# A change to a kernel

A Trainium2 kernel in raw Bass. Each change is traced through the code before it is run; then its result is given, and at the end why.

## The inputs

From the reference program:

~~~python
D_MODEL = 1024
BATCH = 1
SEQ = 256
DEPTH = 2
N_META = 16
N_HEADS = 16
N_KV_HEADS = 4
HEAD_DIM = 64
GROUP = N_HEADS // N_KV_HEADS
WINDOW = 128
BLOCK = 128
ATTN_SCALE = 1.0 / math.sqrt(HEAD_DIM)
Q_DIM = N_HEADS * HEAD_DIM
KV_DIM = N_KV_HEADS * HEAD_DIM
QKV_DIM = Q_DIM + 2 * KV_DIM
NEG_INF = -1e30
NUM_BUCKETS = 32
MAX_EXACT = NUM_BUCKETS // 2
MAX_DISTANCE = 128
RWKV_HEAD = 64
RWKV_HEADS = D_MODEL // RWKV_HEAD
D_DECAY_LORA = 64
D_AAA_LORA = 64
D_GATE_LORA = 160
GN_EPS = 64e-5
D_FF = int(round(8 * D_MODEL / 3 / 256)) * 256
N_EXPERTS = 8
TOP_K = 2
D_FF_EXPERT = 7 * D_MODEL // 2
ALPHA = (2 * DEPTH) ** 0.25
BETA = (8 * DEPTH) ** -0.25
LN_EPS = 1e-5
N_ATTN = (DEPTH + 1) // 2
N_RWKV = DEPTH // 2
kernel_name = "hybrid_swa_sink_rwkv7_moe_deepnorm"
~~~

The reference program's inputs, by name, type and shape:

~~~text
x: float32 [1, 256, 1024]
meta_tokens: float32 [16, 1024]
rel_bias: float32 [32, 16]
ln_mix_g: float32 [2, 1024]
ln_mix_b: float32 [2, 1024]
ln_ffn_g: float32 [2, 1024]
ln_ffn_b: float32 [2, 1024]
attn_w_qkv: float32 [1, 1024, 1536]
attn_b_qkv: float32 [1, 1536]
attn_sinks: float32 [1, 16]
attn_w_o: float32 [1, 1024, 1024]
rwkv_mu: float32 [1, 6, 1024]
rwkv_w0: float32 [1, 1024]
rwkv_w1: float32 [1, 1024, 64]
rwkv_w2: float32 [1, 64, 1024]
rwkv_a0: float32 [1, 1024]
rwkv_a1: float32 [1, 1024, 64]
rwkv_a2: float32 [1, 64, 1024]
rwkv_g1: float32 [1, 1024, 160]
rwkv_g2: float32 [1, 160, 1024]
rwkv_k_k: float32 [1, 1024]
rwkv_k_a: float32 [1, 1024]
rwkv_r_k: float32 [1, 16, 64]
rwkv_w_rkv: float32 [1, 3, 1024, 1024]
rwkv_lnx_g: float32 [1, 1024]
rwkv_lnx_b: float32 [1, 1024]
rwkv_w_o: float32 [1, 1024, 1024]
ffn_w_gu: float32 [1, 1024, 5632]
ffn_w_down: float32 [1, 2816, 1024]
moe_router: float32 [1, 1024, 8]
moe_w_gu: float32 [1, 8, 1024, 7168]
moe_w_down: float32 [1, 8, 3584, 1024]
~~~

## The kernel

This version passes the check below. Parts that the changes do not touch are left out, as marked.

~~~python
from contextlib import ExitStack
import numpy as np
import concourse.bass as bass
from concourse import mybir
from concourse.alu_op_type import AluOpType as ALU
F32, I32 = mybir.dt.float32, mybir.dt.int32
F32R = mybir.dt.float32r
ACT = mybir.ActivationFunctionType
AX = mybir.AxisListType
P = 128
D = 1024
KC = D // P
# ... lines 13 to 16 left out
D_FF, D_FFE, EXPERTS = 2816, 3584, 8
# ... lines 18 to 104 left out
GROUPS = D_FFE // (QUADS * PIECE)
KT = PIECE // 32
OUT_PIECE = D // QUADS
BIG = 2 * QUADS * PIECE
PH = KC // 2
BIG_GU = 2 * GROUPS * PH
BIG_EXPERT = BIG_GU + D_FFE * D // P // BIG
N_BIG = EXPERTS * BIG_EXPERT
BIG_SLOTS = 8
IN_RING = [2, 3, 0, 1]
IN_ARENA, IN_ROWS = 3, 1
CAP = 96
TOKENS = T - N_META
TT = TOKENS // P
# ... lines 119 to 131 left out
LAST = EXPERTS - 1
# ... lines 133 to 140 left out
def build(nc, A, OUT):
    ctx = ExitStack()
    with ctx:
        def sb(name, shape, dtype=F32):
            return ctx.enter_context(nc.sbuf_tensor(name, shape, dtype))
        def sem(name):
            return ctx.enter_context(nc.semaphore(name))
        ring = sb("ring", [P, SLOTS, TILES * P])
        h = sb("h", [P, KC, T])
        with nc.sbuf_tensor("z", [P, KC, T], F32) as z, nc.sbuf_tensor("sq", [P, KC, T], F32) as sq:
# ... lines 151 to 161 left out
        with nc.sbuf_tensor("arena", [P, ARENA], F32) as arena, nc.sbuf_tensor("spare", [P, SPARE], F32) as spare:
# ... lines 163 to 170 left out
        expert_rows = nc.dram_tensor("expert_rows", (1 + LAST * CAP, D), F32, kind="Internal").ap()
# ... lines 172 to 233 left out
        g2 = carve(17408, 2, D)
        w2a2 = carve(19584, D)
# ... lines 236 to 258 left out
        x_all = sb("x_all", [P, KC, EXPERTS * CAP])
        hid_T = sb("hid_T", [P, GROUPS, BLOCKS, PIECE])
        hn_hi = sb("hn_hi", [P, TT, D], F32R)
        hn_lo = sb("hn_lo", [P, TT, D], F32R)
        ROWS_AT = KC * EXPERTS * CAP + GROUPS * BLOCKS * PIECE
        WORK_AT = ROWS_AT + 2 * TT * D
        experts = sb("experts", [P, ARENA - WORK_AT - 4 * TILES * P])
        w_hi = sb("w_hi", [P, 2, TILES * P], F32R)
        w_lo = sb("w_lo", [P, 2, TILES * P], F32R)
        put = sb("put", [P, EXPERTS, TOKENS], F32R)
        gates_hl = sb("gates_split", [P, TT, 2, EXPERTS], F32R)
        ones = sb("ones", [P, P])
        taken = [0]
        def next_of(*shape):
            taken[0] += int(np.prod(shape))
            return carve(taken[0] - int(np.prod(shape)), *shape, memory=experts)
        hid = next_of(BLOCKS, PIECE)
        y_rows = next_of(D)
        logits_T = y_rows[0:EXPERTS, 0:TOKENS]
        router = next_of(KC, EXPERTS)
        lg = next_of(TT, EXPERTS)
        cmp_a = next_of(TT, EXPERTS, EXPERTS)
        cmp_b = next_of(TT, EXPERTS, EXPERTS)
        before = next_of(EXPERTS, EXPERTS)
        sel = next_of(TT, EXPERTS)
        ex = next_of(TT, EXPERTS)
        top = next_of(TT)
        gates = next_of(TT, EXPERTS)
        place = next_of(TT, EXPERTS)
        slot_gate = next_of(EXPERTS)
        most = next_of(1)
        row_gate = next_of(2, TT)
        row_of = next_of(2, TT)
        places = next_of(PASSES * CAP + P)
        numbers = places[:, 0:PASSES * CAP]
        tri = places[:, PASSES * CAP:PASSES * CAP + P]
        BIG_AT = ARENA - IN_ARENA * BIG
        assert WORK_AT + taken[0] <= BIG_AT and IN_ROWS * BIG <= 2 * TT * D
        ring_flat = ring[:, :, :].rearrange("p s c -> p (s c)")
        big = [ring_flat[:, BIG * i:BIG * (i + 1)] for i in IN_RING]
        big += [carve(BIG_AT + BIG * i, BIG) for i in range(IN_ARENA)] + [carve(ROWS_AT + BIG * i, BIG) for i in range(IN_ROWS)]
        BIG_FREE = [[n for n in range(SL_MOE - SLOTS, SL_MOE)
                     if BIG * i < TILES * P * (n % SLOTS + 1) and TILES * P * (n % SLOTS) < BIG * (i + 1)]
                    for i in IN_RING]
        sq_flat = sq_r[:, :, :].rearrange("p k t -> p (k t)")
        pick = sq_flat[:, 0:TT * EXPERTS * CAP].rearrange("p (t e c) -> p t e c", t=TT, e=EXPERTS)
        z_rows = z[:, :, :].rearrange("p k t -> p (k t)")[:, 0:TT * D].rearrange("p (t d) -> p t d", t=TT)
        gb = h[:, :, :].rearrange("p k t -> p (k t)")[:, 0:2 * D].rearrange("p (i d) -> p i d", i=2)
        stats, mean_var = rstd[:, 0:24].rearrange("p (t c) -> p t c", t=TT), rstd[:, 24:28].rearrange("p (t c) -> p t c", t=TT)
        off_mean, warm = rstd[:, 28:30], rstd[:, 30:31]
# ... lines 309 to 315 stand in the diff
        first_part, first_hi = [sem(f"first_slab_part{i}") for i in range(3)], sem("first_slab_quarters_rounded")
        part_hi, part_lo = sem("slab_quarters_rounded"), sem("slab_quarters_split")
        h_hi_set, h_split = sem("h_rounded"), sem("h_split")
        dense_sig, dense_gate, gu_free = sem("dense_sigmoid"), sem("dense_gate"), sem("dense_hidden")
        dense_hi, dense_split = sem("dense_hidden_rounded"), sem("dense_hidden_split")
        mix_hi_set, mix_split = sem("mix_rounded"), sem("mix_split")
        out_hi_set, out_split = sem("rwkv_out_rounded"), sem("rwkv_out_split")
        gated = sem("expert_sigmoids")
        rows_set, gate_used = sem("hidden_rows_set"), sem("gate_times_sigmoid")
        hidT_set = sem("hidden_T_set")
        big_loaded = [sem(f"expert_slab_loaded{j}") for j in range(BIG_SLOTS)]
        big_used = sem("expert_slab_multiplied")
        hn_ps, hn_hi_set, hn_split = sem("tokens_T_in_psum"), sem("tokens_T_rounded"), sem("tokens_T_split")
        x_ps, x_kept_a, x_kept_v = sem("gathered_in_psum"), sem("gathered_kept_by_scalar"), sem("gathered_kept_by_vector")
        s_early, s_const = sem("vectors_and_eye_loaded"), sem("consts_loaded")
        s_sink_cols, s_vrows = sem("sink_columns_set"), sem("value_rows_moved")
        s_attn = sem("attn_consts_loaded")
        s_h0_rest = sem("h0_rest_loaded")
        s_h0, s_bv, s_sinks = sem("h0_loaded"), sem("value_bias_loaded"), sem("sinks_loaded")
        s_lora1, s_lora2 = sem("lora_in_loaded"), sem("lora_out_loaded")
        s_router = sem("router_loaded")
        s_line_ps = sem("bias_line_in_psum")
        s_line = sem("bias_line_kept")
        s_line_out = sem("bias_line_stored")
        s_bias = [sem(f"bias{t}_loaded") for t in range(len(Q_TILES))]
        s_ones = sem("ones_row_set")
        qkv_kept = sem("qkv_kept")
        sc_ps, sc_dve = sem("scores_in_psum"), sem("scores_dve_steps")
        sc_exp, sc_norm = sem("probs_exponentiated"), sem("probs_normalised")
        nrm = sem("norm_steps")
        pT_ps, pT_kept = sem("probs_T_in_psum"), sem("probs_T_kept")
        o_ps, o_kept, o_split = sem("attn_out_in_psum"), sem("attn_out_rounded"), sem("attn_out_split")
        scattered = sem("expert_out_scattered")
        zsum = [sem(f"residual{i}_added") for i in range(4)]
        z_front = [sem(f"residual{i}_six_tiles_summed") for i in range(3)]
        ln_pe = [sem(f"ln{i}_sums") for i in range(4)]
        ln_dve = [sem(f"ln{i}_vector_steps") for i in range(4)]
        ln_act = [sem(f"ln{i}_scalar_steps") for i in range(4)]
        mixed, xx_steps = sem("mixed"), sem("shift_steps")
        rkv_kept = sem("rkv_kept")
        l1_ps, l1_kept = sem("lora_in_psum"), sem("lora_kept")
        l2_ps, l2_kept, g_kept = sem("lora_out_in_psum"), sem("lora_wa_kept"), sem("lora_g_kept")
        r_kept = sem("r_times_decay_kept")
        rk_steps, rk_set = sem("receptance_times_key"), sem("bonus_terms_set")
        pads = sem("pads_cleared")
        pre_dve, pre_act, pre_pe = sem("prep_vector_steps"), sem("prep_scalar_steps"), sem("prep_sums")
        c_dve, c_pe = sem("chunk_vector_steps"), sem("chunk_products")
        c_act, c_pool = sem("chunk_scalar_steps"), sem("chunk_gpsimd_steps")
        gn_dve, gn_act, gn_pe = sem("gn_vector_steps"), sem("gn_scalar_steps"), sem("gn_sums")
        gn_pool = sem("gn_centered_gated")
        rt_pe, rt_dve, rt_act = sem("router_products"), sem("router_vector_steps"), sem("router_scalar_steps")
        picked = sem("picks_built")
        yn_rounded, yn_split = sem("expert_out_rounded"), sem("expert_out_split")
        last_out = sem("blocks_of_last_expert_out_in_psum")
        y_moved_a, y_moved_v = sem("out_rows_moved_by_scalar"), sem("out_rows_moved_by_vector")
        slots_ps, slots_kept = sem("slot_gates_in_psum"), sem("slot_gates_kept")
        put_ps, put_kept = sem("puts_in_psum"), sem("puts_kept")
        s_out = sem("out_stored")
# ... lines 374 to 380 stand in the diff
            return ((6, 7, 5)[b], 0) if last else (6 + b // 2, OUT_PIECE * (b % 2))
        def moved(j, b, last=False):
            bank, at = out_at(b, last)
            return (y_rows[BLK * b:BLK * (b + 1), OUT_PIECE * j:OUT_PIECE * (j + 1)],
                    PS[BLK * j:BLK * (j + 1), bank, at:at + OUT_PIECE])
        block = ctx.enter_context(nc.Block())
        @block.sync
        def _(sp):
            sp.dma_start(rbias[0:33, :], A["rel_bias"]).then_inc(s_attn, 16)
            sp.dma_start(onehot[0:33, :], A["onehot"]).then_inc(s_attn, 16)
            sp.dma_start(h[:, 0:4, :], A["h0"][:, 0:4, :]).then_inc(s_h0, 16)
            sp.dma_start(h[:, 4:KC, :], A["h0"][:, 4:KC, :]).then_inc(s_h0_rest, 16)
            for i in range(4):
                sp.dma_start(quarter(ring[:, 0, :], i), quarter(A["slabs"][0, :, :], i))\
                  .then_inc(loaded[0] if i == 3 else first_part[i], 16)
            for j in range(1, SLOTS):
                if j == SL_WO:
                    for s in s_bias:
                        sp.wait_ge(s, 32)
                sp.dma_start(ring[:, j, :], A["slabs"][j, :, :]).then_inc(loaded[j], 16)
            def more_slabs(first, last, used):
                whole = -(-first // SLOTS), last // SLOTS
                for n in range(first, SLOTS * whole[0]):
                    sp.wait_ge(used, n - SLOTS + 1)
                    sp.dma_start(ring[:, n % SLOTS, :], A["slabs"][n, :, :]).then_inc(loaded[n % SLOTS], 16)
                with sp.Fori(*whole) as i:
                    for j in range(SLOTS):
                        sp.wait_ge(used, SLOTS * i + (j - SLOTS + 1))
                        sp.dma_start(ring[:, j:j + 1, :],
                                     A["slabs"][bass.ds(SLOTS * i + j, 1), :, :].rearrange("s p c -> p s c"))\
                          .then_inc(loaded[j], 16)
                for n in range(SLOTS * whole[1], last):
                    sp.wait_ge(used, n - SLOTS + 1)
                    sp.dma_start(ring[:, n % SLOTS, :], A["slabs"][n, :, :]).then_inc(loaded[n % SLOTS], 16)
            more_slabs(SLOTS, SL_MOE, slab_taken)
            def load_big(j, n):
                sp.dma_start(big[j].unsqueeze(1), A["moe"][bass.ds(n, 1), :, :].rearrange("s p c -> p s c"))\
                  .then_inc(big_loaded[j], 16)
            for j in range(len(IN_RING)):
                sp.wait_ge(slab_taken, max(BIG_FREE[j]) + 1)
                load_big(j, j)
            sp.wait_ge(slab_used, SL_MOE)
            for j in range(len(IN_RING), BIG_SLOTS - IN_ROWS):
                load_big(j, j)
            sp.wait_ge(x_ps, JOBS)
            for j in range(BIG_SLOTS - IN_ROWS, BIG_SLOTS):
                load_big(j, j)
            with sp.Fori(1, N_BIG // BIG_SLOTS) as i:
                for j in range(BIG_SLOTS):
                    sp.wait_ge(big_used, BIG_SLOTS * i + (j - BIG_SLOTS + 1))
                    load_big(j, BIG_SLOTS * i + j)
            sp.wait_ge(rt_dve, RT_FLAG)
            with sp.If(sp.value_load(flag[0:1, 0:1]) > 0):
                with sp.Fori(0, PASSES - 1) as i:
                    for j in range(BIG_SLOTS):
                        sp.wait_ge(big_used, N_BIG * i + (N_BIG + j - BIG_SLOTS + 1))
                        if j == BIG_SLOTS - IN_ROWS:
                            sp.wait_ge(x_ps, JOBS * i + 2 * JOBS)
                        load_big(j, j)
                    with sp.Fori(1, N_BIG // BIG_SLOTS) as c:
                        for j in range(BIG_SLOTS):
                            sp.wait_ge(big_used, N_BIG * i + BIG_SLOTS * c + (N_BIG + j - BIG_SLOTS + 1))
                            load_big(j, BIG_SLOTS * c + j)
            sp.dma_start(gb[:, :, :], A["last_norm"].unsqueeze(0).broadcast_to([P, 2, D])).then_inc(s_last_norm, 16)
            for c in range(4):
                t, at = last_part(c)
                sp.wait_ge(last_out_set, c + 1)
                sp.dma_start(OUT[:, t, at], z_rows[:, t, at]).then_inc(s_out, 16)
            sp.wait_ge(s_out, 16 * 4)
        @block.gpsimd
        def _(pool):
# ... lines 452 to 492 left out
            def sum_front(l):
                cols = columns_of(l)
                pool.wait_ge(zsum[l], 2)
                pool.tensor_tensor(out=sq[:, KC - 1, cols], in0=z[:, 0, cols], in1=z[:, 1, cols], op=ALU.add)\
                    .then_inc(z_front[l], 1)
                for m in range(2, FRONT):
                    pool.wait_ge(zsum[l], m + 1)
                    pool.wait_ge(z_front[l], m - 1)
                    pool.tensor_tensor(out=sq[:, KC - 1, cols], in0=sq[:, KC - 1, cols], in1=z[:, m, cols], op=ALU.add)\
# ... lines 502 to 513 left out
                n, q = tokens_of(c), c % 2
                def mask(name):
                    i = MASKS.index(name)
                    return masks[:, i:i + 1, 0:n].broadcast_to([P, KC // 2, n])
                if part == "first":
                    for g in range(2):
                        at = (slice(None), slice(4 * g, 4 * g + 4), slice(0, n))
                        pool.wait_ge(c_dve, DV["b_ra", c, 0, g])
                        pool.tensor_tensor(out=ttm[q][at], in0=ltm[q][at], in1=mask("low2T"), op=ALU.mult)\
                            .then_inc(c_pool, 1)
                    for g in range(2):
                        at = (slice(None), slice(4 * g, 4 * g + 4), slice(0, n))
                        pool.wait_ge(c_pool, PV["ttm0", c, 0, g])
                        pool.tensor_tensor(out=ttm[q][at], in0=ttm[q][at], in1=mask("eye64"), op=ALU.add)\
                            .then_inc(c_pool, 1)
                elif part == "level":
                    for g in range(2):
                        at = (slice(None), slice(4 * g, 4 * g + 4), slice(0, n))
                        if len(levels_done) >= 2:
                            pool.wait_ge(c_pe, PT[("u", *levels_done[-2], g)])
                        pool.tensor_tensor(out=otm[len(levels_done) % 2][at], in0=ltm[q][at],
                                           in1=mask(f"off{LEVELS[level[0]]}"), op=ALU.mult).then_inc(c_pool, 1)
                    levels_done.append((c, level[0]))
                elif part == "x" and c:
                    at = (slice(None), slice(None), slice(START[c], START[c] + n))
                    pool.tensor_tensor(out=z[at], in0=r_[at], in1=k_[at], op=ALU.mult).then_inc(rk_steps, 1)
                    pool.wait_ge(rk_steps, c)
                    pool.tensor_tensor(out=z[at], in0=z[at], in1=v_all("r_k", n), op=ALU.mult).then_inc(rk_set, 1)
            for m in range(KC):
                pool.wait_ge(gn_dve, GN_NORMED + m)
                pool.tensor_tensor(out=gated_y[:, m, TEXT], in0=r_[:, m, TEXT], in1=g_[:, m, TEXT], op=ALU.mult)\
                    .then_inc(gn_pool, 1)
            sum_front(2)
            pool.wait_ge(slab_used, SL_O2 + 1)
            pool.dma_start(router[:, :, :], A["router"]).then_inc(s_router, 16)
            pool.dma_start(before[:, :, :], A["before"]).then_inc(s_router, 16)
            pool.dma_start(places, A["places"][:, 0:PASSES * CAP + P]).then_inc(s_router, 16)
            pool.dma_start(ones[:, :], A["places"][:, PASSES * CAP + P:]).then_inc(s_router, 16)
            pool.wait_ge(z_front[2], FRONT - 1)
            pool.memset(y_rows[CAP:CAP + 1, :], 0.0).then_inc(no_row, 1)
            pool.wait_ge(no_row, 1)
            pool.dma_start(expert_rows[0:1, :], y_rows[CAP:CAP + 1, :]).then_inc(s_rows_out, 16)
            for e in range(LAST):
                pool.wait_ge(y_moved_a, 2 * e + 2)
                pool.wait_ge(y_moved_v, 2 * e + 2)
                pool.dma_start(expert_rows[1 + CAP * e:1 + CAP * (e + 1), :], y_rows[0:CAP, :]).then_inc(s_rows_out, 16)
# ... lines 560 to 572 stand in the diff
                def mm(out, w, x, start, stop):
                    return pe.matmul(out, x, w, start=start, stop=stop) if tokens_stay else \
                        pe.matmul(out, w, x, start=start, stop=stop)
                if whole:
                    pe.wait_ge(hi_set, n + 1)
                for i, (c, hi, lo, out, start, stop) in enumerate(pieces):
                    if before is not None:
                        before(i)
                    w = w_hi[:, b, width * c:width * (c + 1)]
                    mm(out, w, hi, start, False)
                    last = mm(out, w, lo, False, False)
                last.then_inc(hi_free, 1)
                pe.wait_ge(slab_taken, n + 1)
                for c, hi, lo, out, start, stop in pieces:
                    last = mm(out, w_lo[:, b, width * c:width * (c + 1)], hi, False, stop)
                last.then_inc(slab_used, 1)
            def linear(base, outs, chunks, x_hi, x_lo, ready, kept=None, before_out=0, cols=slice(0, T)):
                for n in range(base, base + outs * chunks // TILES):
                    tiles = [(t, *divmod((n - base) * TILES + t, chunks)) for t in range(TILES)]
                    if n == base and chunks < TILES:
                        tiles.sort(key=lambda x: (x[2], x[1]))
                    def before(i):
                        _, m, k = tiles[i]
                        if k == 0 and m == 2 and base == SL_DN:
                            pe.wait_ge(gu_free, FT + 2)
                        if k == 0 and kept is not None and m + before_out >= 8:
                            pe.wait_ge(kept, m + before_out - 7)
                        if m == 0:
                            pe.wait_ge(ready[0], ready[1](k))
                    products(n, n % 2, P, [(t, x_hi(k), x_lo(k), PS[:, m, cols], k == 0, k == chunks - 1)
                                           for t, m, k in tiles], before=before)
            def keep_clock(n, bank):
                for _ in range(n):
                    mm = pe.matmul(PS[:, bank, 0:P], same_head[:, :], ones_d[:, :], start=True, stop=True)
                return mm
            def layer_norm(l):
                cols = columns_of(l)
                n = (cols.stop - cols.start) // 4
                if l < 3:
                    pe.wait_ge(z_front[l], FRONT - 1)
                    mm = pe.matmul(PS[:, 0, cols], ones_d[:, :], sq[:, KC - 1, cols], start=True, stop=False)
                    if l == 0:
                        mm.then_inc(gu_free, 2)
                    for k in range(FRONT, KC):
                        pe.wait_ge(zsum[l], k + 1)
                        mm = pe.matmul(PS[:, 0, cols], ones_d[:, :], z[:, k, cols], start=False, stop=k == KC - 1)
                    mm.then_inc(ln_pe[l], 1)
                for k in range(KC):
                    pe.wait_ge(ln_act[l], k + 1)
                    for j in range(4):
                        mm = pe.matmul(PS[32 * j:32 * j + 32, 1, 0:n], ones_d[:, 0:32], by_group(sq[:, k, cols])[:, j, :],
# ... lines 624 to 871 left out
            def group_norm():
# ... lines 873 to 876 left out
                for m in range(KC):
                    pe.wait_ge(gn_act, m + 1)
                    for j in range(4):
                        mm = pe.matmul(PS[32 * j:32 * j + 32, 0, 0:CH], to_head[:, m, :],
                                       by_group(sq[:, m, TEXT])[:, j, :], start=m == 0, stop=m == KC - 1)
# ... lines 882 to 1081 left out
            def scatter(q, e, part):
                pe.wait_ge(yn_split, 2 * q + (part + 1 - 2 * LAST))
# ... lines 1084 to 1090 left out
            def expert(o, q, e, stored=False):
                by_block = e == LAST
# ... lines 1093 to 1099 left out
                def gate_or_up(i, w):
                    phase, bank = i // PH, 3 * (i // PH % 2)
                    if i == PH:
                        if not e:
                            pe.wait_ge(put_kept, 2 * o + 2)
                        elif not stored:
                            pe.wait_ge(zsum[3], 4 * q - (2 + 4 * LAST))
# ... lines 1107 to 1110 left out
                    for c in range(2):
                        k = 2 * (i % PH) + c
                        mm = pieces(lambda j, b: PS[quad(j), bank + b, 0:PIECE],
                                    lambda b: x_all[:, k, CAP * e + BLK * b:CAP * e + BLK * (b + 1)],
# ... lines 1115 to 1117 left out
                def down(i, w, blocks=range(BLOCKS)):
                    if i == 0 and e and 0 in blocks:
                        if stored:
                            pe.wait_ge(y_moved_a, 2 * q)
                            pe.wait_ge(y_moved_v, 2 * q)
                        else:
                            pe.wait_ge(zsum[3], 4 * q - 4 * LAST)
# ... lines 1125 to 1140 left out
                for i in range(BIG_GU if by_block else BIG_EXPERT):
                    pe.wait_ge(big_loaded[i % BIG_SLOTS], 16 * BIG_EXPERT // BIG_SLOTS * q + 16 * (i // BIG_SLOTS + 1))
                    w = big[i % BIG_SLOTS]
                    (gate_or_up(i, w) if i < BIG_GU else down(i - BIG_GU, w)).then_inc(big_used, 1)
                    if e == 0:
                        if i == BIG_SLOTS_AT:
                            gates_of_slots(o, LAST if stored else 0)
                        if i == BIG_PUT:
                            slots_to_tokens(o, LAST if stored else 0)
                    elif i == BIG_SCATTER and not stored:
                        scatter(q - 1, e - 1, 0)
                        scatter(q - 1, e - 1, 1)
                if by_block:
                    for b in range(BLOCKS):
                        for i in range(BIG_GU, BIG_EXPERT):
                            if b == 0:
                                pe.wait_ge(big_loaded[i % BIG_SLOTS],
                                           16 * BIG_EXPERT // BIG_SLOTS * q + 16 * (i // BIG_SLOTS + 1))
                            mm = down(i - BIG_GU, big[i % BIG_SLOTS], [b])
                            if i == BIG_EXPERT - 1:
                                mm.then_inc(last_out, 1)
                            elif b == BLOCKS - 1:
                                mm.then_inc(big_used, 1)
                    keep_clock(14, 0).then_inc(big_used, 1)
            gather(0)
            for e in range(EXPERTS):
                expert(0, e, e, stored=True)
            scatter(EXPERTS - 1, EXPERTS - 1, 0)
            scatter(EXPERTS - 1, EXPERTS - 1, 1)
            with pe.If(pe.value_load(flag[0:1, 0:1]) > 0):
                with pe.Fori(1, PASSES) as i:
                    tokens_to_rows(0)
                    tokens_to_rows(1)
                    pe.wait_ge(zsum[3], 4 * EXPERTS * i - 4 * LAST)
# ... lines 1175 to 1180 left out
        def _(act):
# ... lines 1182 to 1194 left out
            def layer_norm(l):
                cols = columns_of(l)
                for k in range(KC):
                    act.wait_ge(ln_dve[l], k + 1)
                    act.activation(sq[:, k, cols], z[:, k, cols], ACT.Square).then_inc(ln_act[l], 1)
# ... lines 1200 to 1378 left out
            for m in range(KC):
                act.wait_ge(gn_dve, GN_NORMED + m)
                act.activation(sq[:, m, TEXT], r_[:, m, TEXT], ACT.Square).then_inc(gn_act, 1)
            act.wait_ge(gn_dve, GN_SUM)
            act.activation(rstd[:, 0:CH], rstd[:, 0:CH], ACT.Sqrt).then_inc(gn_act, 1)
            round_slab(SL_O2 + 1)
            for k in range(KC):
                act.wait_ge(gn_dve, gn_out(k))
                act.activation(out_hi[:, k, TEXT], r_[:, k, TEXT], ACT.Copy).then_inc(out_hi_set, 1)
            for n in range(SL_O2 + 2, SL_MOE):
                round_slab(n)
            layer_norm(2)
            def round_rows(o):
                for t in range(TT):
                    act.wait_ge(hn_ps, TT * o + (t + 1))
                    act.activation(hn_hi[:, t, :].rearrange("p (b c) -> p b c", b=2), PS[:, 2 * t:2 * t + 2, :],
                                   ACT.Copy).then_inc(hn_hi_set, 1)
            def keep_gathered(o):
                for j in range(0, JOBS, 2):
                    half, k = divmod(j, KC)
                    act.wait_ge(x_ps, JOBS * o + (j + 1))
                    act.activation(x_all[:, k, HALF * half:HALF * (half + 1)], PS[:, X_BANK[j % 8], 0:HALF],
                                   ACT.Copy).then_inc(x_kept_a, 1)
            def expert(o, q, e, stored=False):
                if e and stored:
                    move_out(q - 1, e)
                elif e:
                    move_out(q - 1)
                    round_rows_out(q - 1, e - 1)
                elif stored:
                    act.wait_ge(put_ps, 1)
                    act.activation(put[0:CAP, LAST, :], PS[0:CAP, 7, TOKENS:2 * TOKENS], ACT.Copy).then_inc(put_kept, 2)
                else:
                    act.wait_ge(put_ps, o + 1)
                    for c in range(2):
                        act.activation(put[0:CAP, 4 * c:4 * c + 4, :].rearrange("p (b e) t -> p b (e t)", b=2),
                                       PS[0:CAP, 4 + 2 * c:6 + 2 * c, :], ACT.Copy).then_inc(put_kept, 1)
                for g in range(GROUPS):
                    act.wait_ge(big_used, BIG_EXPERT * q + 2 * PH * g + PH)
                    if e or g:
                        act.wait_ge(hidT_set, GROUPS * q + g)
                    act.activation(hid, PS[:, 0:BLOCKS, 0:PIECE], ACT.Sigmoid).then_inc(gated, 1)
            def move_out(q, stored=0):
                act.wait_ge(big_used, BIG_EXPERT * q + BIG_EXPERT)
                if stored:
                    act.wait_ge(s_rows_out, 16 * stored)
                for j in (0, 2):
                    for b in range(BLOCKS):
                        a = act.activation(*moved(j, b), ACT.Copy)
                    a.then_inc(y_moved_a, 1)
            def round_last_out(o, q, stored=False):
# ... lines 1430 to 1436 stand in the diff
                    if b < BLOCKS - 1:
                        a = act.activation(*moved(2, b, True), ACT.Copy)
# ... lines 1439 to 1444 stand in the diff
                for i in range(2):
                    at = slice(GROUP * i, GROUP * (i + 1))
                    act.wait_ge(y_moved_a, 2 * q + (i + 1))
                    act.wait_ge(y_moved_v, 2 * q + (i + 1))
                    act.activation(yn_hi[0:CAP, at], y_rows[0:CAP, at], ACT.Copy, scale=gate).then_inc(yn_rounded, 1)
            def scale_rows(t):
                act.wait_ge(hn_split, t + 1)
                return act.activation(z_rows[:, t, :].rearrange("p (b c) -> p b c", b=2), PS[:, 2 * t:2 * t + 2, :],
                                      ACT.Copy, scale=ALPHA)
            def last_norm():
                act.wait_ge(last_dve, LAST_SCALED - 4)
                act.activation(mean_var[:, :, 1], mean_var[:, :, 1], ACT.Sqrt).then_inc(last_act, 1)
                for c in range(1, 4):
                    t, at = last_part(c)
                    act.wait_ge(last_dve, LAST_SCALED - 1)
                    act.activation(z_rows[:, t, at], z_rows[:, t, at], ACT.Identity, bias=off_mean[:, t:t + 1],
                                   scale=mean_var[:, t, 1:2]).then_inc(last_act, 1)
            round_rows(0)
            act.wait_ge(rt_dve, RT_EXP)
            act.activation(ex[:, :, :], ex[:, :, :], ACT.Exp).then_inc(rt_act, 1)
            scale_rows(0).then_inc(z_rows_set, 1)
            act.wait_ge(rt_act, 1)
            act.activation(hid[:, 0, 0:1], ex[:, 0, 0:1], ACT.Sigmoid)
            scale_rows(1).then_inc(z_rows_set, 1)
            keep_gathered(0)
            for e in range(EXPERTS):
                expert(0, e, e, stored=True)
            round_last_out(0, LAST, stored=True)
            act.wait_ge(rt_dve, RT_FLAG)
            with act.If(act.value_load(flag[0:1, 0:1]) > 0):
                with act.Fori(1, PASSES) as i:
                    round_rows(i)
                    keep_gathered(i)
                    for e in range(EXPERTS):
                        expert(i, EXPERTS * i + e, e)
                    round_last_out(i, EXPERTS * i + (EXPERTS - 1))
            last_norm()
        @block.vector
        def _(dve):
            class Steps:
                def __init__(self, s, n=0):
                    self.s, self.n = s, n
                def step(self, ins):
                    self.n = self.n + 1
                    ins.then_inc(self.s, 1)
                    dve.wait_ge(self.s, self.n)
# ... lines 1491 to 1514 left out
            def layer_norm(l):
# ... lines 1516 to 1523 left out
                s.mark(dve.tensor_scalar(rstd[:, 0:n], PS[:, 1, 0:n], LN_EPS, 1.0 / D ** 2, ALU.add, ALU.mult))
# ... lines 1525 to 1855 left out
            def keep_gathered(o):
                for j in range(1, JOBS, 2):
                    half, k = divmod(j, KC)
                    dve.wait_ge(x_ps, JOBS * o + (j + 1))
                    dve.tensor_copy(x_all[:, k, HALF * half:HALF * (half + 1)], PS[:, X_BANK[j % 8], 0:HALF])\
# ... lines 1861 to 1866 left out
            build_picks(numbers[:, 0:CAP], 0)
            split_rows(0, 1)
            dve.wait_ge(rt_pe, 4)
            s.step(dve.tensor_reduce(out=most[0:1, :], in_=PS[0:1, 6, 32:32 + EXPERTS], axis=AX.X, op=ALU.max))
            s.step(dve.tensor_scalar(flag[0:1, :], most[0:1, :], CAP + 1.0, None, ALU.is_ge))
            assert s.n == RT_FLAG
            build_picks(numbers[:, 0:CAP], 1)
            dve.wait_ge(rt_act, 1)
            s.step(tt(gates[:, :, :], ex[:, :, :], sel[:, :, :]))
            s.step(dve.tensor_reduce(out=top[:, :], in_=gates[:, :, :], axis=AX.X, op=ALU.add))
            s.step(dve.reciprocal(top[:, :], top[:, :]))
            s.step(tt(gates[:, :, :], gates[:, :, :], top[:, :].unsqueeze(2).broadcast_to(two)))
            s.step(dve.tensor_copy(gates_hl[:, :, 0, :], gates[:, :, :]))
            s.step(tt(gates_hl[:, :, 1, :], gates[:, :, :], gates_hl[:, :, 0, :].bitcast(F32), ALU.subtract))
            assert s.n == RT_GATES
            def keep_slot_gates(o, first):
                dve.wait_ge(slots_ps, o + 1)
                at = 2 * EXPERTS + 1
                dve.tensor_copy(slot_gate[0:CAP, first:], PS[0:CAP, 4, at * first:at * EXPERTS - EXPERTS:at]).then_inc(pads, 1)
                dve.wait_ge(pads, o + 1)
                tt(slot_gate[0:CAP, first:], slot_gate[0:CAP, first:],
                   PS[0:CAP, 4, EXPERTS + at * first:at * EXPERTS:at], ALU.add).then_inc(slots_kept, 1)
            def move_out(q, stored=0):
                dve.wait_ge(big_used, BIG_EXPERT * q + BIG_EXPERT)
                if stored:
                    dve.wait_ge(s_rows_out, 16 * stored)
                for j in (1, 3):
                    for b in range(BLOCKS):
                        y = dve.tensor_copy(*moved(j, b))
                    y.then_inc(y_moved_v, 1)
            def find_rows(s):
                w = LAST
                inside, at = cmp_a[:, :, 0, 0:w], cmp_a[:, :, 1, 0:w]
                s.step(dve.scalar_tensor_tensor(out=inside, in0=place[:, :, 0:w], scalar=float(CAP), in1=sel[:, :, 0:w],
                                                op0=ALU.is_le, op1=ALU.mult))
                for e in range(w):
                    s.mark(dve.tensor_scalar(cmp_a[:, :, 1, e], place[:, :, e], float(CAP * e), None, ALU.add))
                dve.wait_ge(s.s, s.n)
                s.step(tt(at, at, inside))
                s.step(dve.tensor_reduce(out=row_of[:, 0, :], in_=at, axis=AX.X, op=ALU.max))
                s.step(dve.tensor_reduce(out=row_of[:, 1, :], in_=at, axis=AX.X, op=ALU.add))
                s.step(tt(row_of[:, 1, :], row_of[:, 1, :], row_of[:, 0, :], ALU.subtract))
                s.step(dve.tensor_copy(row_index[:, :], row_of[:, :, :].rearrange("p i t -> p (i t)")))
                for i in range(2):
                    same = cmp_a[:, :, 2 + i, 0:w]
                    s.step(tt(same, at, row_of[:, i, :].unsqueeze(2).broadcast_to([P, TT, w]), ALU.is_equal))
                    s.step(tt(same, same, inside))
# ... lines 1914 to 1922 stand in the diff
                    dve.wait_ge(s_rows_out, 16 * (LAST + 1))
                for b in range(BLOCKS):
                    dve.wait_ge(last_out, BLOCKS * o + (b + 1))
                    y = dve.tensor_copy(*moved(1, b, True))
# ... lines 1927 to 1932 stand in the diff
                for i in range(2):
                    at = slice(GROUP * i, GROUP * (i + 1))
                    dve.wait_ge(yn_rounded, 2 * q + (i + 1 - 2 * LAST))
                    dve.scalar_tensor_tensor(out=yn_lo[0:CAP, at], in0=y_rows[0:CAP, at], scalar=slot_gate[0:CAP, e:e + 1],
                                             in1=yn_hi[0:CAP, at].bitcast(F32), op0=ALU.mult, op1=ALU.subtract)\
                       .then_inc(yn_split, 1)
            def add_out(q, part):
                dve.wait_ge(scattered, 2 * q + (part + 1 - 2 * LAST))
                for t in range(TT):
                    at = z_rows[:, t, GROUP * part:GROUP * (part + 1)]
                    tt(at, at, PS[:, 4 + 2 * part + t, :], ALU.add).then_inc(zsum[3], 1)
            def expert(o, q, e, stored=False):
                if e and stored:
                    move_out(q - 1, e)
                elif e:
                    move_out(q - 1)
                    split_rows_out(q - 1, e - 1)
                    add_out(q - 1, 0)
                    add_out(q - 1, 1)
                else:
                    keep_slot_gates(o, LAST if stored else 0)
                for g in range(GROUPS):
                    dve.wait_ge(gated, GROUPS * q + (g + 1))
                    tt(hid, hid, PS[:, 0:BLOCKS, 0:PIECE]).then_inc(gate_used, 1)
                    dve.wait_ge(gate_used, GROUPS * q + (g + 1))
                    dve.wait_ge(big_used, BIG_EXPERT * q + 2 * PH * (g + 1))
                    tt(hid, hid, PS[:, 3:3 + BLOCKS, 0:PIECE]).then_inc(rows_set, 1)
                    dve.wait_ge(rows_set, GROUPS * q + (g + 1))
                    dve.transpose(hid_T[:, g, :, :].rearrange("p b c -> p (b c)"), hid.rearrange("p b c -> p (b c)"))\
                       .then_inc(hidT_set, 1)
# ... lines 1963 to 1970 stand in the diff
                expert(0, e, e, stored=True)
            split_last_out(0, LAST, stored=True)
            with dve.If(dve.value_load(flag[0:1, 0:1]) > 0):
                with dve.Fori(1, PASSES) as i:
                    add_out(EXPERTS * i - 1, 0)
                    add_out(EXPERTS * i - 1, 1)
                    split_rows(i, 0)
                    split_rows(i, 1)
                    build_picks(numbers[:, bass.ds(CAP * i, CAP)], 0)
                    build_picks(numbers[:, bass.ds(CAP * i, CAP)], 1)
                    keep_gathered(i)
                    for e in range(EXPERTS):
                        expert(i, EXPERTS * i + e, e)
                    split_last_out(i, EXPERTS * i + (EXPERTS - 1))
                dve.wait_ge(scattered, 2 * EXPERTS * PASSES - 2 * LAST)
            s = Steps(last_dve)
            for half in range(2):
                dve.wait_ge(scattered, half + 1)
                for t in range(TT):
                    at = z_rows[:, t, GROUP * half:GROUP * (half + 1)]
                    s.mark(tt(at, at, PS[:, 4 + 2 * half + t, :], ALU.add))
                for t in range(TT):
                    dve.wait_ge(last_dve, 4 * half + t + 1)
                    ins = dve.bn_stats(out=stats[:, t, 6 * half:6 * half + 6], in_=z_rows[:, t, GROUP * half:GROUP * (half + 1)])
                    if half and t:
                        s.step(ins)
                    else:
                        s.mark(ins)
            for t in range(TT):
                ins = dve.bn_aggr(out=mean_var[:, t, :], in_=stats[:, t, :])
                if t:
                    s.step(ins)
                else:
                    s.mark(ins)
            s.step(dve.tensor_scalar(mean_var[:, :, 1], mean_var[:, :, 1], LN_EPS, None, ALU.add))
            dve.wait_ge(s_last_norm, 16)
            first_rows, first_at = z_rows[:, 0, 0:GROUP], slice(0, GROUP)
            s.mark(dve.scalar_tensor_tensor(out=first_rows, in0=first_rows, scalar=mean_var[:, 0, 0:1], in1=gb[:, 0, first_at],
                                            op0=ALU.subtract, op1=ALU.mult))
            dve.wait_ge(last_act, 1)
            s.step(dve.reciprocal(mean_var[:, :, 1], mean_var[:, :, 1]))
            s.step(dve.scalar_tensor_tensor(out=off_mean, in0=mean_var[:, :, 0], scalar=-1.0, in1=mean_var[:, :, 1],
                                            op0=ALU.mult, op1=ALU.mult))
            assert s.n == LAST_SCALED - 1
            dve.scalar_tensor_tensor(out=first_rows, in0=first_rows, scalar=mean_var[:, 0, 1:2], in1=gb[:, 1, first_at],
                                     op0=ALU.mult, op1=ALU.add).then_inc(last_out_set, 1)
            for c in range(1, 4):
                t, at = last_part(c)
                dve.wait_ge(last_act, c + 1)
                s.step(tt(z_rows[:, t, at], z_rows[:, t, at], gb[:, 0, at]))
                tt(z_rows[:, t, at], z_rows[:, t, at], gb[:, 1, at], ALU.add).then_inc(last_out_set, 1)
# ... lines 2022 to 2038 left out
def constants():
# ... lines 2040 to 2049 left out
    squares = np.concatenate([eye, np.full((P, P), 1.0 / D, np.float32), same, same / 64], 1).astype(np.float32)
# ... lines 2051 to 2056 left out
    before = np.broadcast_to((np.arange(8)[None, :] < np.arange(8)[:, None]).astype(np.float32), (P, 8, 8))
# ... lines 2058 to 2071 left out
def layout(x, meta_tokens, rel_bias, ln_mix_g, ln_mix_b, ln_ffn_g, ln_ffn_b, attn_w_qkv, attn_b_qkv, attn_sinks,
# ... lines 2073 to 2078 left out
    wq, wk, wv = wqkv[:, :D][:, feats], wqkv[:, D:D + 256], wqkv[:, D + 256:]
# ... lines 2080 to 2084 left out
    for e in range(EXPERTS):
        gate_up = moe_w_gu[0, e].reshape(KC, P, 2, GROUPS, QUADS * PIECE).transpose(3, 2, 0, 1, 4)
        gate_up = gate_up.reshape(BIG_GU, 2, P, QUADS * PIECE).transpose(0, 2, 1, 3).reshape(BIG_GU, P, BIG)
        down = moe_w_down[0, e].reshape(GROUPS, QUADS, KT, 32, D).transpose(1, 3, 0, 2, 4).reshape(P, -1, BIG)
        moe += [gate_up, down.transpose(1, 0, 2)]
    vecs = [ln_mix_g[0], ln_mix_b[0], ln_ffn_g[0], ln_ffn_b[0], ln_mix_g[1], ln_mix_b[1], ln_ffn_g[1], ln_ffn_b[1],
            *rwkv_mu[0][[0, 2, 3, 1, 4, 5]], rwkv_w0[0], rwkv_a0[0], rwkv_k_k[0], rwkv_k_a[0],
            rwkv_r_k[0].reshape(-1), rwkv_lnx_g[0], rwkv_lnx_b[0], bqkv[:D][feats], bqkv[D:D + 256]]
    lora1 = np.concatenate([rwkv_w1[0], rwkv_a1[0], rwkv_g1[0]], 1).reshape(KC, P, 288).transpose(1, 0, 2)
    lora2 = np.zeros((P, 3, D), np.float32)
# ... lines 2095 to 2097 left out
    return {
# ... lines 2099 to 2103 left out
        "b_v": bqkv[None, D + 256:],
# ... lines 2105 to 2110 left out
def kernel(**inputs):
# ... lines 2112 to 2117 left out
    out = nc.dram_tensor("out", (P, TT, D), F32, kind="ExternalOutput").ap()
    build(nc, A, out)
    got = run_bass_kernel_spmd(nc, [arrays], core_ids=[0]).results[0]["out"]
    return np.ascontiguousarray(got.transpose(1, 0, 2).reshape(1, SEQ, D))
~~~

## The check

Each version is built for the chip and then run in the instruction-level simulator with its race detector on. The run must end, and the outputs must be finite and agree with the reference within bounds. A version can fail by a data race, a semaphore race, a deadlock, NaN or inf, wrong values, a read of memory that it has not written, or a refusal by the build. The simulator fills memory that was never written with NaN and refuses most reads of bytes that still belong to an earlier tile.

## Change 1, to the kernel above

~~~diff
--- before.py
+++ after.py
@@ -309,7 +309,8 @@
         def last_part(c):
             return c % TT, slice(GROUP * (c // TT), GROUP * (c // TT + 1))
         yn_hi, yn_lo = sq_flat[:, 0:D], sq_flat[:, D:2 * D]
-        fetched = sq[:, :, :].rearrange("p k t -> p (k t)")[:, 0:TT * D].rearrange("p (t d) -> p t d", t=TT)
+        fetched = [x.rearrange("p k t -> p (k t)")[:, 0:TT * D].rearrange("p (t d) -> p t d", t=TT)
+                   for x in (sq[:, :, :], x_all[:, :, :])]
         loaded = [sem(f"slab_loaded{j}") for j in range(SLOTS)]
         hi_set, slab_taken = sem("slab_rounded"), sem("slab_split")
         hi_free, slab_used = sem("rounded_weights_used"), sem("slab_multiplied")
@@ -374,7 +375,8 @@
         z_rows_set = sem("scaled_rows_of_tokens_set")
         s_last_norm = sem("last_norm_rows_loaded")
         no_row, s_rows_out = sem("row_of_zeros_set"), sem("expert_rows_stored")
-        s_fetched, rows_added = sem("expert_rows_fetched"), sem("expert_rows_added")
+        s_fetched = [sem(f"expert_rows_fetched{i}") for i in range(2)]
+        rows_added = sem("expert_rows_added")
         last_dve, last_act = sem("last_norm_vector_steps"), sem("last_norm_scalar_steps")
         last_out_set = sem("last_norm_parts_out")
         def out_at(b, last):
@@ -560,13 +562,13 @@
             pool.wait_ge(s_rows_out, 16 * (LAST + 1))
             pool.wait_ge(rt_dve, RT_ROWS)
             pool.wait_ge(put_ps, 1)
+            pool.wait_ge(big_used, BIG_EXPERT * LAST + BIG_GU)
+            pool.wait_ge(big_loaded[BIG_SLOTS - 1], 16 * (N_BIG // BIG_SLOTS))
             for i in range(2):
-                if i:
-                    pool.wait_ge(rows_added, TT)
                 for t in range(TT):
-                    pool.indirect_dma_start(out=fetched[:, t, :], out_offset=None, in_=expert_rows,
+                    pool.indirect_dma_start(out=fetched[i][:, t, :], out_offset=None, in_=expert_rows,
                                             in_offset=bass.IndirectOffsetOnAxis(ap=row_index[:, TT * i + t:TT * i + t + 1], axis=0))\
-                        .then_inc(s_fetched, 16)
+                        .then_inc(s_fetched[i], 16)
         @block.tensor
         def _(pe):
             def products(n, b, width, pieces, tokens_stay=False, before=None, whole=True):
@@ -1430,7 +1432,6 @@
                 act.activation(warm, warm, ACT.Sqrt)
                 if stored:
                     act.wait_ge(s_rows_out, 16 * (LAST + 1))
-                    act.wait_ge(rows_added, 2 * TT)
                 for b in range(BLOCKS):
                     act.wait_ge(last_out, BLOCKS * o + (b + 1))
                     a = act.activation(*moved(0, b, True), ACT.Copy)
@@ -1439,6 +1440,8 @@
                     if b:
                         a.then_inc(y_moved_a, 1)
                 act.wait_ge(y_moved_a, 2 * q + 2)
+                if stored:
+                    act.wait_ge(rows_added, 2 * TT)
                 round_rows_out(q, EXPERTS - 1)
             def round_rows_out(q, e):
                 gate = slot_gate[0:CAP, e:e + 1]
@@ -1914,9 +1917,9 @@
                     s.step(tt(same, same, gates[:, :, 0:w]))
                     s.step(dve.tensor_reduce(out=row_gate[:, i, :], in_=same, axis=AX.X, op=ALU.add))
             def add_rows(i):
-                dve.wait_ge(s_fetched, 16 * TT * (i + 1))
+                dve.wait_ge(s_fetched[i], 16 * TT)
                 for t in range(TT):
-                    dve.scalar_tensor_tensor(out=z_rows[:, t, :], in0=fetched[:, t, :], scalar=row_gate[:, i, t:t + 1],
+                    dve.scalar_tensor_tensor(out=z_rows[:, t, :], in0=fetched[i][:, t, :], scalar=row_gate[:, i, t:t + 1],
                                              in1=z_rows[:, t, :], op0=ALU.mult, op1=ALU.add).then_inc(rows_added, 1)
             def split_last_out(o, q, stored=False):
                 if stored:
@@ -1927,6 +1930,8 @@
                     if b == BLOCKS - 1:
                         y.then_inc(y_moved_v, 1)
                     y = dve.tensor_copy(*moved(3, b, True))
+                    if b < 2 and stored:
+                        add_rows(b)
                 dve.tensor_copy(*moved(2, BLOCKS - 1, True)).then_inc(y_moved_v, 1)
                 split_rows_out(q, EXPERTS - 1)
             def split_rows_out(q, e):
@@ -1963,8 +1968,6 @@
                     if e == 0 and g == 0 and stored:
                         find_rows(s)
                         assert s.n == RT_ROWS
-                    if e == LAST and stored:
-                        add_rows(g)
             keep_gathered(0)
             dve.wait_ge(z_rows_set, TT)
             for e in range(EXPERTS):
~~~

### Trace

1. The hunks, in order.
   - `fetched` becomes a list of two views: the first 2048 columns of `sq` and the first 2048 columns of `x_all`.
   - `s_fetched` becomes two semaphores. `rows_added` stays single.
   - Pool drops `wait_ge(rows_added, TT)` between the two fetch rounds, adds waits on `big_used` and `big_loaded[7]`, and gathers into `fetched[i]` under `s_fetched[i]`.
   - ACT's `wait_ge(rows_added, 2 * TT)` moves from before the block moves to just before `round_rows_out`.
   - `add_rows(i)` waits only on `s_fetched[i]` for 32 and reads `fetched[i]`.
   - DVE calls `add_rows(b)` for b = 0, 1 inside `split_last_out`, and the call in the `g` loop of `expert` goes away.

2. Constants. The old call `add_rows(g)` ran once per group, and `row_gate` has two rows, so GROUPS = 2. With QUADS = 4 (`moved` runs j over 0 to 3) this gives PIECE = 448 and BIG = 3584. PH = 4, BIG_GU = 16, the down slabs number 28672/3584 = 8, BIG_EXPERT = 24 and N_BIG = 192. CAP = 96 with three banks `(6, 7, 5)` gives BLOCKS = 3 and BLK = 32.

3. Does the new view fit? `x_all` has 8 x 768 = 6144 columns and the view takes 2048, so k = 0, 1 and part of 2. `sq` has 8 x 272 = 2176 columns. Both are F32 SBUF, legal for an indirect DMA issued from GpSimd and for a DVE operand. The DMA writes every byte before DVE waits for it. In bounds.

4. Can the fetch overwrite `x_all` while PE still reads it? PE reads it in `gate_or_up`, through `x_all[:, k, CAP * e + BLK * b:...]`. The last expert has q = 7 and runs `range(BIG_GU)` first, each slab ending in `.then_inc(big_used, 1)`. The value after its slab 15 is 168 + 16 = 184, exactly the wait `BIG_EXPERT * LAST + BIG_GU`. Matmuls complete in order by the Trainium skill's TensorE page, so every read has finished. The writes by `keep_gathered` precede those reads. Closed.

5. Does the wait `big_loaded[7] >= 16 * 24 = 384` get met? SP's last trip has i = 23. For j = 0 it waits for 184 - 7 = 177, for j = 7 it waits for 184. The gate and up slabs alone bring `big_used` to 184, so slab 191 is issued without the down work. Its completion gives 384. Pool then goes on. No circle here.

6. Does the moved work deadlock? DVE in `split_last_out` waits `s_rows_out >= 128`. Pool has already issued those stores: one zero row plus seven experts. For b = 0 DVE waits `last_out >= 1`, copies, then waits `s_fetched[0] >= 32`. Pool needs 128, RT_ROWS, `put_ps`, 184 and 384, none of which needs anything from `split_last_out`. PE's visible block loop only counts `last_out`, and ACT now waits for `rows_added` after its moves. ACT's last wait of 4 is met once `add_rows(1)` ends. The run can proceed.

7. Is `fetched[0]` safe against `yn_hi` and `yn_lo`, which share its bytes? ACT waits `rows_added >= 4` before `round_rows_out` writes `yn_hi`. DVE writes `yn_lo` after `yn_rounded`, which ACT raises later. So all fetched reads precede them. `pick` lies in the same bytes, but the wait on `put_ps` puts Pool after the products that used it.

8. Can pass 1 of the overflow branch write `x_all` too early? ACT's `keep_gathered(1)` comes after its wait for `rows_added`, and DVE's comes after its own reads of `fetched[1]` and after its wait for `yn_rounded`, which ACT raises only behind that wait. Both gathers had landed before those reads. Nothing is left open.

9. Do the split semaphores mix increments? Each one receives two gathers, 16 + 16 = 32, and DVE waits for the full 32. No partial value is used.

10. What orders `add_rows(0)` before `add_rows(1)`? Both run `dve.scalar_tensor_tensor(out=z_rows[:, t, :], ..., in1=z_rows[:, t, :], ...)`. Round 1 therefore reads and overwrites what round 0 wrote.
    - Before the change, Pool waited `rows_added >= 2` ahead of the second gathers and DVE waited `s_fetched >= 64`. One path was round 0 writes, `rows_added`, Pool, gathers, DVE.
    - After it, `fetched[1]` is issued with no wait on `rows_added`, and `s_fetched[1] >= 32` can be full before round 0 starts.

11. Does another wait restore the order? The DVE sequence is: wait `last_out` 1, copies for b = 0, wait `s_fetched[0]` 32, add(0, t=0), add(0, t=1), wait `last_out` 2, copies `moved(1, 1)` and `moved(3, 1)`, wait `s_fetched[1]` 32, add(1, t=0), add(1, t=1). `last_out` 2 is raised by PE's `down` for block 1. In the printed lines PE takes nothing from `rows_added`, and the only remaining waiter on it is ACT, with 4. Lines 1125 to 1140 of `down` are left out, but no printed wait carries `rows_added` to PE. So no completion signal of add(0, t) reaches DVE before add(1, t).

12. Does queue order on one engine suffice? The skill's VectorE page says that the DRAIN does not make a same-engine read-after-write safe, and that the compiler treats one as needing a semaphore. It also says that one intervening DVE op removes the measured staleness, and here three ops stand between each pair. On silicon the values may well come out right. The check, however, looks for orderings. The surrounding code waits for its own semaphore even across intervening ops: the final `bn_stats` for t = 0 waits `last_dve >= 4 * half + 1` although another `tt` stands between. `find_rows` likewise waits for all seven marks. Under that discipline the read-modify-write of `z_rows` is unordered on every schedule.

13. Later uses of `z_rows` are covered. ACT takes `rows_added` 4, then `yn_rounded`, `yn_split` and `scattered` lead back to DVE before the final adds. ACT and DVE read the last output in different partition quadrants as `moved` gives them, which adds no new bank access.

14. Weighing: space, liveness and the reuse of `x_all` all close. The unordered pair is round 0's write of `z_rows[:, t, :]` against round 1's read and write on DVE, whose ordering went with Pool's removed wait and the move of `add_rows` out of the `g` loop. It is met on every schedule. The doubt is whether intervening DVE ops satisfy the detector. The forecast is a reported data race on `z_rows`.

Verdict before the run: it fails with a data race (chance of passing: 14 in 100).

### Result

The version failed with a data race.

~~~text
RaceCondition: Single-core race (core 0)
READ(z) without proper synchronization with prior op WRITE(z) which is DVE instruction #810, but this READ is only synchronized with DVE instructions through #807.
Prior Instruction I-21702 : DVE TensorScalarPtr wait:S[expert_rows_fetched0]>=32 out=[dt.float32@z_set:[[2176, 128], [1, 1024]]] in=[dt.float32@sq_set:[[2176, 128], [1, 1024]], dt.float32@experts_set+2843:[[7680, 128], [1, 1]], dt.float32@z_set:[[2176, 128], [1, 1024]]] op0=AluOpType.mult reverse0=False op1=AluOpType.add reverse1=False apply_transpose=False is_tensor_scalar_addr=False is_scalar_tensor_tensor=True is_tensor_tensor_scan=False negate_second_output=False  update:S[expert_rows_added]++1
Current Instruction I-21708 : DVE TensorScalarPtr wait:S[expert_rows_fetched1]>=32 out=[dt.float32@z_set:[[2176, 128], [1, 1024]]] in=[dt.float32@x_all_set:[[6144, 128], [1, 1024]], dt.float32@experts_set+2845:[[7680, 128], [1, 1]], dt.float32@z_set:[[2176, 128], [1, 1024]]] op0=AluOpType.mult reverse0=False op1=AluOpType.add reverse1=False apply_transpose=False is_tensor_scalar_addr=False is_scalar_tensor_tensor=True is_tensor_tensor_scan=False negate_second_output=False  update:S[expert_rows_added]++1
~~~

## Trying a fix

Steps 10 and 11 found this. I-21702, DVE #810, is round 0's write of `z_rows[:, 0, :]`; I-21708 is round 1's read, synchronized only through #807. `s_fetched[1]` carries no round 0 completion. DVE must wait for `rows_added` at TT, without putting Pool's wait back.

~~~diff
--- before.py
+++ after.py
@@ -1918,4 +1918,6 @@
                     s.step(dve.tensor_reduce(out=row_gate[:, i, :], in_=same, axis=AX.X, op=ALU.add))
             def add_rows(i):
+                if i:
+                    dve.wait_ge(rows_added, TT)
                 dve.wait_ge(s_fetched[i], 16 * TT)
                 for t in range(TT):
~~~

Only the two adds of round 0 have raised `rows_added` when DVE waits for TT = 2, so the wait covers both writes of `z_rows`. They stand earlier in DVE order, so no deadlock arises; increments 3 and 4 follow the wait, and ACT still waits for 4. The gathers stay independent. The remaining risk is a hidden race on `x_all` or in the left-out lines, which steps 4, 7 and 8 make unlikely. Chance of passing: 90 in 100.

The patched version passed the check.

The pass confirms that the added DVE wait cures the fault for the check; the patched version was not run on a chip. It gives up no part of the change: Pool still issues both gather rounds without waiting for `rows_added`. The run does not prove any hunk alone. "DVE must wait for `rows_added` at TT" is too strong: a separate semaphore raised by both round 0 adds would give the same order.

## Why change 1 failed

The deciding rule, from the message, is that DVE program order alone does not satisfy the checker for a read after a write. Before the change, round 0's completion came back to DVE through Pool's `pool.wait_ge(rows_added, TT)` and the second gathers, and also through DVE's own wait for `gate_used` in the next group of `expert`, which stood between the two calls of `add_rows`.

The Trainium skill's VectorE page denies that DRAIN makes such a read safe, but reports that one intervening DVE op removed the stale read. Three stand here.

On a chip. Only the checker objects to this; by the code and the pages no harm to the result on a chip follows (not run).

The trace in hindsight. The forecast was right. Steps 10 and 11 decided it. Step 12 correctly counted three DVE operations between the pair, and the result settles its doubt: they do not satisfy the detector.

Step 6 is false in "PE's visible block loop only counts `last_out`": it also waits on `big_loaded` and increments `big_used`. Slab 191's load is reachable at 184, so the conclusion stands, and the patched version ran to its end. Its "Pool has already issued those stores" is too strong as well: nothing makes Pool issue the last store before DVE reaches its wait for 128. That store needs only `y_moved_a` and `y_moved_v` at 14, which `move_out` raises before `split_last_out`, so the wait is still met.

Step 13 is false in "in different partition quadrants": both engines read quadrant 2, ACT through `moved(2, b, True)` for b = 0, 1 in banks 6 and 7, and DVE through `moved(2, BLOCKS - 1, True)` in bank 5. The banks differ and the change leaves these reads as they were, so its conclusion that no new bank access is added stands.

Step 11 rested partly on left-out lines of `down`; the message, with its bound #807, bears it out. The counts 184, 384, 128 and the former 64 hold.

To carry over. When a producer's wait is removed so that two DMA rounds can overlap, check whether it also carried the order between the consumer's own read-modify-writes of one accumulator. Intervening DVE operations did not replace a semaphore wait for this checker.
